# A change to a kernel

A Trainium2 kernel in Tile for eight cores. Each change is traced through the code before it is run; then its result is given, and at the end why.

## The inputs

From the reference program:

~~~python
D_MODEL = 1024
BATCH = 1
SEQ = 1024
DEPTH = 1
D_MIX = D_MODEL
HEAD_DIM = 64
D_ATTN = D_MIX // 2
N_Q_HEADS = D_ATTN // HEAD_DIM
N_KV_HEADS = 2
Q_PER_KV = N_Q_HEADS // N_KV_HEADS
WINDOW = 128
BLOCK = WINDOW
D_SSM = D_MIX - D_ATTN
SSM_GROUP = 16
N_SSM_GROUPS = D_SSM // SSM_GROUP
STATE = 64
D_KV = N_KV_HEADS * HEAD_DIM
D_IN = D_ATTN + 2 * D_KV + D_SSM
D_FF = ((8 * D_MODEL // 3 + 127) // 128) * 128
N_MOD = 9
EPS = 1e-6
kernel_name = "hybrid_swa_sinks_s5_macaron_sandwich_adaln"
~~~

The reference program's inputs, by name, type and shape, before any split over the cores:

~~~text
x: bfloat16 [1, 1024, 1024]
c: bfloat16 [1, 1024]
w_ada: bfloat16 [1, 1024, 9216]
b_ada: bfloat16 [1, 9216]
g_pre_ff1: bfloat16 [1, 1024]
g_post_ff1: bfloat16 [1, 1024]
w1_gate: bfloat16 [1, 1024, 2816]
w1_up: bfloat16 [1, 1024, 2816]
w1_down: bfloat16 [1, 2816, 1024]
g_pre_mix: bfloat16 [1, 1024]
g_post_mix: bfloat16 [1, 1024]
w_in: bfloat16 [1, 1024, 1280]
attn_sinks: bfloat16 [1, 8]
ssm_a_re: bfloat16 [1, 32, 64]
ssm_a_im: bfloat16 [1, 32, 64]
ssm_log_step: bfloat16 [1, 32]
ssm_b_re: bfloat16 [1, 32, 64, 16]
ssm_b_im: bfloat16 [1, 32, 64, 16]
ssm_c_re: bfloat16 [1, 32, 16, 64]
ssm_c_im: bfloat16 [1, 32, 16, 64]
ssm_d: bfloat16 [1, 512]
ssm_w_glu: bfloat16 [1, 512, 512]
ssm_b_glu: bfloat16 [1, 512]
g_attn_out: bfloat16 [1, 512]
g_ssm_out: bfloat16 [1, 512]
w_out: bfloat16 [1, 1024, 1024]
g_pre_ff2: bfloat16 [1, 1024]
g_post_ff2: bfloat16 [1, 1024]
w2_gate: bfloat16 [1, 1024, 2816]
w2_up: bfloat16 [1, 1024, 2816]
w2_down: bfloat16 [1, 2816, 1024]
~~~

## The kernel

This version passes the check below. Parts that the changes do not touch are left out, as marked.

~~~python
import numpy as np
import ml_dtypes
from concourse import bass, mybir
from concourse.libnrt import (
    PhysicalAddress,
    get_dma_mask_from_physical,
    logical_to_physical_core_id,
)
BF = mybir.dt.bfloat16
F32 = mybir.dt.float32
ACT = mybir.ActivationFunctionType
ALU = mybir.AluOpType
AX = mybir.AxisListType
ET = mybir.EngineType
EPS = 1e-6
NEG = -1.0e30
MAGIC = 12582912.0
TWO_PI = 6.283185
INV_2PI = 0.15915494309189535
CORES = ("core_a", "core_b", "hbm")
CHUNKS = [(0, 384), (384, 512), (896, 512)]
DCHUNKS = [(0, 4), (4, 4), (8, 3)]
MT_OF = [(0, 0), (0, 1), (0, 2)] + [(1, i) for i in range(4)] + [(2, i) for i in range(4)]
# ... lines 24 to 71 left out
def _phys(rank_global, node):
    return logical_to_physical_core_id(rank_global, node & 1, trn_type="TRN2")
def kernel(tc, ins, outs):
    with tc.manual_schedule():
        _kernel(tc, ins, outs)
def _kernel(tc, ins, outs):
    nc = tc.nc
    V, S, G, PE, SP = nc.vector, nc.scalar, nc.gpsimd, nc.tensor, nc.sync
# ... lines 80 to 85 left out
    def after(inst, dep):
        tc.add_manual_dep(
            inst.ins, dep.ins.name,
            mybir.DependencyInfo(mybir.DependencyClass.Sync, mybir.DependencyReason.DATA),
            reason="throttle",
        )
        return inst
    with (
        tc.tile_pool(name="const", bufs=1) as cp,
        tc.tile_pool(name="wts", bufs=9) as wp,
        tc.tile_pool(name="work", bufs=1) as sb,
        tc.tile_pool(name="psum", bufs=7, space=bass.MemoryType.PSUM) as pp,
        tc.tile_pool(name="psum2", bufs=1, space=bass.MemoryType.PSUM) as pp2,
    ):
        def psum():
            return pp.tile([128, 512], F32, tag="ps", name="ps")
        def flat(t):
            return t[:].rearrange("p a b -> p (a b)")
        adar1 = cp.tile([128, 128], BF, name="adar1")
        adar2 = cp.tile([128, 4, 128], BF, name="adar2")
        recv = cp.tile([128, 1024], BF, name="recv")
        kvp = cp.tile([128, 258], BF, name="kvp")
        rcv16 = cp.tile([48, 8, 512], BF, name="rcv16")
        urcv = rcv16[0:16]
        yrcv = rcv16[32:48]
        h3 = cp.tile([128, 2, 8, 128], BF, name="h3")
        x_own = cp.tile([128, 1024], BF, name="x_own")
        x_par = cp.tile([128, 1024], BF, name="x_par")
        csb = cp.tile([128, 1], BF, name="csb")
        w_ada = [wp.tile([128, 4096], BF, tag="w", name="wada")]
        S.dma_start(out=csb[:], in_=ins["c"].rearrange("o p -> p o"), allow_slow_non_contiguous=True)
        SP.dma_start(out=w_ada[0][:, 0:2048], in_=ins["w_ada"][0][:, 0:2048])
        for arm in tc.SwitchCoreId([ET.SP], n=512):
            r = int(arm.logical) % 8
            SP.dma_start(out=x_own[:], in_=ins["x"][0, r * 128 : r * 128 + 128, :])
            r ^= 1
            SP.dma_start(out=x_par[:], in_=ins["x"][0, r * 128 : r * 128 + 128, :])
        cbf = cp.tile([128, 144], BF, name="cbf")
        S.dma_start(out=cbf[:], in_=d_small[:])
        ident = cbf[:, 0:128]
        sel16 = cbf[:, 128:144]
        g1r = cp.tile([8, 128], BF, name="g1r")
        S.dma_start(out=g1r[:], in_=ins["g_pre_ff1"][0].rearrange("(j c) -> j c", c=128))
        badar = cp.tile([16, 5, 128], BF, name="badar")
        V.memset(badar[:], 0.0)
# ... lines 131 to 135 left out
        with cc_cm as cc:
# ... lines 137 to 154 left out
            for arm in tc.SwitchCoreId([ET.Pool], n=512):
                if int(arm.logical) % 8 == 0:
                    G.dma_start(
                        out=badar[:, 0:4, :],
                        in_=ins["b_ada"][0, 0:8192].rearrange("(g j c) -> j g c", j=16, c=128),
                    )
                    G.dma_start(
                        out=badar[0:8, 4, :],
                        in_=ins["b_ada"][0, 8192:9216].rearrange("(j c) -> j c", c=128),
                    )
            wps = pp2.tile([128, 512], F32, name="wps")
            def keep_warm(n):
                for _ in range(n):
                    PE.matmul(wps[:], lhsT=ident, rhs=h1[:, 0, 0:4, :], start=True, stop=True)
            big = []
            def wdma(out_ap, in_ap, dep=None, depth=2):
                inst = SP.dma_start(out=out_ap, in_=in_ap)
                if len(big) >= depth:
                    after(inst, big[-depth])
                if dep is not None:
                    after(inst, dep)
                big.append(inst)
                return inst
            def load_gu(pref, ci, dep=None, first=False):
                c0, n = CHUNKS[ci]
                tiles = []
                for nm in ("gate", "up"):
                    t = wp.tile([128, 8, n], BF, tag="w", name=f"w{nm}")
                    if first and nm == "up":
                        tiles.append(t)
                        continue
                    wdma(t[:], ins[f"{pref}_{nm}"][0, :, c0 : c0 + n].rearrange("(k p) n -> p k n", p=128), dep)
                    tiles.append(t)
                return tiles
            def load_dn(pref, ci, dep=None):
                f0, n = DCHUNKS[ci]
                t = wp.tile([128, 4, 1024], BF, tag="w", name="wdn")
                wdma(t[:, 0:n, :],
                     ins[f"{pref}_down"][0, f0 * 128 : (f0 + n) * 128, :].rearrange("(f p) n -> p f n", p=128), dep)
                return t
            w1gu = [load_gu("w1", 0, first=True)]
            eps_t = cp.tile([128, 1], F32, name="eps_t")
            V.memset(eps_t[:], EPS)
            cvec = cp.tile([128, 1], BF, name="cvec")
            adas2 = cp.tile([16, 4, 128], BF, name="adas2")
            V.memset(adas2[:], 0.0)
            rows = cp.tile([64, 128], BF, name="rows")
            V.memset(rows[:], 0.0)
            gp16 = cp.tile([16, 3, 128], BF, name="gp16")
            V.memset(gp16[:], 1.0)
            st = cp.tile([128, 80], F32, name="st")
            nst = [0]
            def stat():
                nst[0] += 1
                return st[:, nst[0] - 1 : nst[0]]
            cact = cp.tile([128, 2], F32, name="cact")
            S.activation(cact[:, 0:1], csb[:], ACT.Tanh, scale=0.5)
            V.tensor_scalar(cact[:, 1:2], cact[:, 0:1], 1.0, 0.5, ALU.add, ALU.mult)
            V.tensor_tensor(cvec[:], cact[:, 1:2], csb[:], ALU.mult)
            def ada_group(g, n):
                ps = psum()
                for j in range(n):
                    col = (g * 16 + j) * 128
                    wt = w_ada[col // 4096]
                    o = col % 4096
                    PE.matmul(ps[:, j : j + 1], lhsT=wt[:, o : o + 128], rhs=cvec[:], start=True, stop=True)
                mc_ = sb.tile([128, 16], BF, tag="mc", name="mc", bufs=4)
                V.tensor_copy(mc_[:, 0:n], ps[:, 0:n])
                return mc_
            def ada_rows(mc_, n):
                ps = psum()
                PE.matmul(ps[0:n, 0:128], lhsT=mc_[:, 0:n], rhs=ident, start=True, stop=True)
                return ps[0:n, 0:128]
            mrow = ada_rows(ada_group(0, 16), 16)
            adas1 = cp.tile([16, 128], BF, name="adas1")
            ada1_evac = V.tensor_tensor(adas1[:], mrow, badar[:, 0, :], ALU.add)
            cc.remote_dma_broadcast_einops(adar1[:], adas1[:], remote_sem=s_ada1, repeat="R j c -> S (R j) c")
            cc.wait_inc(s_ada1, 16, acquire=[adar1[:]])
            for _ in range(7):
                PE.matmul(wps[:], lhsT=ident, rhs=x_own[:, 0:512], start=True, stop=True)
            wdma(w1gu[0][1][:], ins["w1_up"][0, :, 0:384].rearrange("(k p) n -> p k n", p=128), ada1_evac)
            w1gu.append(load_gu("w1", 1))
            wdma(w_ada[0][:, 2048:4096], ins["w_ada"][0][:, 2048:4096])
            t = wp.tile([128, 4096], BF, tag="w", name="wada")
            wdma(t[:, 0:1024], ins["w_ada"][0][:, 8192:9216])
            w_ada += [None, t]
            w1gu.append(load_gu("w1", 2))
            t = wp.tile([128, 4096], BF, tag="w", name="wada")
            wdma(t[:], ins["w_ada"][0][:, 4096:8192])
            w_ada[1] = t
            w1dn = [load_dn("w1", i) for i in range(3)]
            biast = cp.tile([128, 8, 256], BF, name="biast")
            wdma(biast[:].rearrange("p a b -> p (a b)"), d_bias[:])
            win_v = ins["w_in"][0].rearrange("(k p) n -> p k n", p=128)
            stu = wp.tile([128, 8, 512], BF, tag="w", name="stu")
            wdma(stu[:], win_v[:, :, 768:1280])
            stq = wp.tile([128, 8, 512], BF, tag="w", name="stq")
            wdma(stq[:], win_v[:, :, 0:512])
            wkg = wp.tile([128, 4096], BF, tag="w", name="wkg")
            w_kv = wkg[:, 0:2048].rearrange("p (k n) -> p k n", k=8)
            w_glu = wkg[:, 2048:4096].rearrange("p (k n) -> p k n", k=4)
            wdma(w_kv, win_v[:, :, 512:768])
            wdma(w_glu, ins["ssm_w_glu"][0].rearrange("(k p) n -> p k n", p=128))
            w_o = []
            w_u = wp.tile([128, 8, 4, 8, 16], BF, tag="wu", name="w_u", bufs=1)
            w_q = wp.tile([128, 8, 4, 2, 64], BF, tag="wq", name="w_q", bufs=1)
            w2gu = []
            r0 = 0
            for nm, n in (("g_pre_ff1", 8), ("g_pre_mix", 8), ("g_pre_ff2", 8),
                          ("g_attn_out", 4), ("g_ssm_out", 4), ("ssm_b_glu", 4)):
                if nm != "g_pre_ff1":
                    G.dma_start(out=rows[r0 : r0 + n, :], in_=ins[nm][0].rearrange("(j c) -> j c", c=128))
                r0 += n
            for nm in ("ssm_a_re", "ssm_a_im"):
                G.dma_start(out=rows[r0 : r0 + 4, :].rearrange("g (t p) -> g t p", t=2),
                            in_=ins[nm][0].unsqueeze(1).to_broadcast([4, 2, 64]))
                r0 += 4
            G.dma_start(out=rows[r0 : r0 + 4, :].rearrange("m (t h) -> m t h", t=8),
                        in_=ins["ssm_d"][0].rearrange("(m h) -> m h", h=16).unsqueeze(1).to_broadcast([4, 8, 16]))
            lst = cp.tile([128, 4], BF, name="lst")
            G.dma_start(out=lst[:], in_=ins["ssm_log_step"][:].to_broadcast([128, 4]))
            fcst = cp.tile([128, 147], F32, name="fcst")
            G.dma_start(out=fcst[:], in_=d_fc[:])
            bst = cp.tile([128, 2, 4, 16], BF, name="bst")
            for hf, (na, nb) in enumerate((("ssm_b_re", "ssm_b_im"), ("ssm_b_im", "ssm_b_re"))):
                for k, nm in enumerate((na, nb)):
                    G.dma_start(out=bst[k * 64 : k * 64 + 64, hf],
                                in_=ins[nm][0].rearrange("g p h -> p g h"))
            cst = cp.tile([64, 2, 128], BF, name="cst")
            for hf, (na, nb) in enumerate((("ssm_c_re", "ssm_c_im"), ("ssm_c_im", "ssm_c_re"))):
                for k, nm in enumerate((na, nb)):
                    G.dma_start(out=cst[:, hf, k * 64 : k * 64 + 64],
                                in_=ins[nm][0].rearrange("g h p -> (g h) p"))
            for gi, nm in enumerate(("g_post_ff1", "g_post_mix", "g_post_ff2")):
                o = (0, 8, 0)[gi]
                G.dma_start(out=gp16[o : o + 8, gi, :], in_=ins[nm][0].rearrange("(j c) -> j c", c=128))
            sinkb = cp.tile([128, 8], BF, name="sinkb")
            G.dma_start(out=sinkb[:], in_=ins["attn_sinks"][:].to_broadcast([128, 8]))
            selu = cp.tile([16, 8, 128], BF, name="selu")
            G.dma_start(out=selu[:].rearrange("p a b -> p (a b)"), in_=d_selu[:])
            junk = sb.tile([128, 1024], BF, tag="junk", name="junk")
            rw = cp.tile([128, 4], F32, name="rw")
            I32 = mybir.dt.int32
            ri = cp.tile([128, 4], I32, name="ri")
            def newton(y, v, t, dst, c):
                V.tensor_scalar(t, y, y, v, ALU.mult, ALU.mult)
                V.scalar_tensor_tensor(dst, t, -c, y, ALU.add, ALU.mult)
            def rstd_steps(src, dst, col, scale=1.0):
                v, y, t = vn[:, 3 * col : 3 * col + 1], vn[:, 3 * col + 1 : 3 * col + 2], vn[:, 3 * col + 2 : 3 * col + 3]
                i_ = ri[:, col : col + 1]
                return [
                    lambda: V.tensor_scalar(v, src, scale, EPS, ALU.mult, ALU.add),
                    lambda: V.tensor_scalar(i_, v.bitcast(I32), 1, None, ALU.logical_shift_right),
                    lambda: V.tensor_scalar(y.bitcast(I32), i_, -1.0, 1597463007.0, ALU.mult, ALU.add),
                    lambda: V.tensor_scalar(t, y, y, v, ALU.mult, ALU.mult),
                    lambda: V.scalar_tensor_tensor(y, t, -3.0, y, ALU.add, ALU.mult),
                    lambda: V.tensor_scalar(t, y, y, v, ALU.mult, ALU.mult),
                    lambda: V.scalar_tensor_tensor(dst, t, -12.0, y, ALU.add, ALU.mult),
                ]
            def rstd_bits(src, dst, col=0, scale=1.0):
                for op in rstd_steps(src, dst, col, scale):
                    op()
            vn = cp.tile([128, 12], F32, name="vn")
            def rstd_act(v, dst):
                S.activation(rw[:, 2:3], v, ACT.Abs_reciprocal_sqrt)
                newton(rw[:, 2:3], v, rw[:, 3:4], dst, 3.0)
            def warm(func):
                S.activation(rw[:, 1:2], eps_t[:], func)
            def diag_of(r_ap, f):
                dg = sb.tile([128, 128], BF, tag="diag", name="diag", bufs=2)
                V.tensor_scalar(dg[:], ident, r_ap, f, ALU.mult, ALU.mult)
                return dg
# ... lines 327 to 336 left out
            def mod_cols(ps, col, src):
                PE.matmul(ps[:, col : col + 16], lhsT=src, rhs=sel16, start=True, stop=True)
                return ps[:, col : col + 16]
            a1 = cp.tile([128, 8], F32, name="a1")
            sh1 = cp.tile([128, 8], F32, name="sh1")
            gv1 = cp.tile([128, 8], F32, name="gv1")
# ... lines 343 to 364 left out
            h1 = cp.tile([128, 2, 8, 128], BF, name="h1")
# ... lines 366 to 368 left out
            def ff_gu(hT, wgu, mid=None, split=0):
                act = sb.tile([128, 11, 256], BF, tag="act", name="act", bufs=2)
                def half(ps, m, tt):
                    ci, mi = MT_OF[m]
                    for b in range(2):
                        c0 = b * 256 + tt * 128
                        for k in range(8):
                            PE.matmul(ps[:, c0 : c0 + 128], lhsT=wgu[ci][b][:, k, mi * 128 : mi * 128 + 128],
                                      rhs=hT[:, tt, k, :], start=(k == 0), stop=(k == 7))
                pre = [psum() for _ in range(split)]
                for m in range(split):
                    half(pre[m], m, 1)
                for m in range(11):
                    ci, mi = MT_OF[m]
                    if m < split:
                        ps = pre[m]
                        half(ps, m, 0)
                    else:
                        ps = psum()
                        for b in range(2):
                            for k in range(8):
                                PE.matmul(ps[:, b * 256 : b * 256 + 256],
                                          lhsT=wgu[ci][b][:, k, mi * 128 : mi * 128 + 128],
                                          rhs=hT[:, :, k, :], start=(k == 0), stop=(k == 7))
                    th = sb.tile([128, 256], F32, tag="th", name="th", bufs=2)
                    S.activation(th[:], ps[:, 0:256], ACT.Tanh, scale=0.5)
                    t1 = sb.tile([128, 256], F32, tag="t1", name="t1", bufs=2)
                    V.scalar_tensor_tensor(t1[:], th[:], 1.0, ps[:, 0:256], ALU.add, ALU.mult)
                    last_act[0] = V.tensor_tensor(act[:, m, :], t1[:], ps[:, 256:512], ALU.mult)
                    if mid is not None:
                        mid(m)
                return act
            def ff_dn(act, wdn, tt, hf, stop=True):
                ps = psum()
                for f in range(11):
                    PE.matmul(ps[:], lhsT=act[:, f, tt * 128 : tt * 128 + 128],
                              rhs=wdn[f // 4][:, f % 4, hf * 512 : hf * 512 + 512],
                              start=(f == 0), stop=(stop and f == 10))
                return ps
            HS = [slice(0, 512), slice(512, 1024)]
            def ff_down(act, wdn, sem, gaB, fill=()):
                fill = list(fill) + [None] * 4
                snd = sb.tile([128, 1024], BF, tag="snd", name="snd")
                p0, p1 = psum(), psum()
                for f0, f1 in ((0, 8), (8, 11)):
                    for hf, p_ in ((0, p0), (1, p1)):
                        for f in range(f0, f1):
                            PE.matmul(p_[:], lhsT=act[:, f, 0:128], rhs=wdn[f // 4][:, f % 4, HS[hf]],
                                      start=(f == 0), stop=(f == 10))
                    if f0 == 0 and fill[0]:
                        fill[0]()
                S.copy(snd[:, 0:512], p0[:])
                V.tensor_copy(snd[:, 512:1024], p1[:])
                p2p(lambda me: me ^ 1, recv[:], snd[:], sem)
                cc.wait_inc(sem, 16, acquire=[recv[:]])
                if fill[3]:
                    fill[3]()
                if fill[1]:
                    fill[1]()
                warm(ACT.Abs_reciprocal_sqrt)
                own = [ff_dn(act, wdn, 1, 0, False)]
                if fill[2]:
                    fill[2]()
                for c in QS[1:]:
                    ps = psum()
                    for f in range(11):
                        PE.matmul(ps[:, 0:256], lhsT=act[:, f, 128:256], rhs=wdn[f // 4][:, f % 4, c],
                                  start=(f == 0), stop=False)
                        if c.start == 512 and f == 6:
                            PE.matmul(own[0][:], lhsT=ident, rhs=recv[:, HS[0]], start=False, stop=True)
                    PE.matmul(ps[:, 0:256], lhsT=ident, rhs=recv[:, c], start=False, stop=True)
                    own.append(ps)
                own = [own[0][:], own[1][:, 0:256], own[2][:, 0:256]]
                return own
            QS = [slice(0, 512), slice(512, 768), slice(768, 1024)]
            def post_norm(srcs, sq_scale, gaB, res, x_out, xb=None, ra=None):
                g = sb.tile([128, 1024], F32, tag="f", name="g", bufs=2)
                ss = [stat() for _ in QS]
                s01, v, r = stat(), stat(), stat()
                y, t = rw[:, 2:3], rw[:, 3:4]
                for i, c in enumerate(QS):
                    S.activation(junk[:, c], srcs[i], ACT.Square, scale=sq_scale, accum_out=ss[i])
                    if i < 2:
                        V.tensor_tensor(g[:, c], srcs[i], gaB[:, c], ALU.mult)
                    if i == 1:
                        V.tensor_tensor(s01, ss[0], ss[1], ALU.add)
                if ra is None:
                    V.tensor_scalar(v, s01, ss[2], EPS, ALU.add, ALU.add)
                else:
                    ra2 = stat()
                    V.tensor_scalar(ra2, ra, ra, 0.25, ALU.mult, ALU.mult)
                    V.tensor_scalar(v, s01, ss[2], ra2, ALU.add, ALU.mult)
                    V.tensor_scalar(v, v, EPS, None, ALU.add)
                S.activation(y, v, ACT.Abs_reciprocal_sqrt)
                V.tensor_tensor(g[:, QS[2]], srcs[2], gaB[:, QS[2]], ALU.mult)
                V.tensor_scalar(t, y, y, v, ALU.mult, ALU.mult)
                if ra is not None:
                    V.tensor_scalar(y, y, ra, -0.5, ALU.mult, ALU.mult)
                V.scalar_tensor_tensor(r, t, -3.0, y, ALU.add, ALU.mult)
                for c in HS if xb is None else QS:
                    V.scalar_tensor_tensor(x_out[:, c], g[:, c], r, res[:, c], ALU.mult, ALU.add)
                if xb is None:
                    return None
                s2 = [stat() for _ in QS]
                s01, w, r2 = stat(), stat(), stat()
                for i, c in enumerate(QS):
                    S.activation(junk[:, c], x_out[:, c], ACT.Square, scale=1.0 / 32.0, accum_out=s2[i])
                V.tensor_copy(xb[:, HS[0]], x_out[:, HS[0]])
                V.tensor_tensor(s01, s2[0], s2[1], ALU.add)
                V.tensor_scalar(w, s01, s2[2], EPS, ALU.add, ALU.add)
                S.activation(y, w, ACT.Abs_reciprocal_sqrt)
                V.tensor_copy(xb[:, HS[1]], x_out[:, HS[1]])
                newton(y, w, t, r2, 3.0)
                return diag_of(r2, -0.5)
            vecs = cp.tile([128, 64], F32, name="vecs")
            GP1, GP2, GP3, GAT, GSM, BGL, ARE, AIM, DCO = 0, 8, 16, 24, 28, 32, 36, 40, 44
            fillers = {}
            def filler(m):
                def add(fn):
                    fillers.setdefault(m, []).append(fn)
                    return fn
                return add
            mcs = {}
            def ada_finish(g):
                n = 16 if g < 4 else 8
                mrow = ada_rows(mcs[g], n)
                if g == 3:
                    V.tensor_tensor(adas2[0:n, g - 1, :], mrow, badar[0:n, g, :], ALU.add)
                else:
                    gi = {1: 0, 2: 1, 4: 2}[g]
                    tmp = sb.tile([16, 128], F32, tag="tmp", name="tmp", bufs=2)
                    V.tensor_tensor(tmp[0:n, :], mrow, badar[0:n, g, :], ALU.add)
                    V.tensor_tensor(adas2[0:n, g - 1, :], tmp[0:n, :], gp16[0:n, gi, :], ALU.mult)
            for _g, _m in ((1, 4), (4, 5), (2, 8), (3, 9)):
                @filler(_m)
                def _(g=_g):
                    mcs[g] = ada_group(g, 16 if g < 4 else 8)
            for _g, _m in ((1, 8), (4, 9)):
                @filler(_m)
                def _(g=_g):
                    ada_finish(g)
            def ada_send():
                ada_finish(2)
                ada_finish(3)
                cc.remote_dma_broadcast_einops(
                    adar2[:].rearrange("p g c -> p (g c)"), adas2[:].rearrange("p g c -> p (g c)"),
                    remote_sem=s_ada2, repeat="R j f -> S (R j) f")
                cc.wait_inc(s_ada2, 16, acquire=[adar2[:]])
                for arm in tc.SwitchCoreId([ET.Pool], n=512):
                    if int(arm.logical) % 8 == 0:
                        G.memset(biast[:, :, 0:128], NEG)
            mods = {}
            gaB = {}
            def make_mods():
                ps = psum()
                mc = [mod_cols(ps, 16 * g, adar2[:, g, :]) for g in range(4)]
                for nm, gsh, osh, gsc, osc, gv in (("2", 1, 8, 2, 0, GP2), ("3", 3, 0, 3, 8, GP3)):
                    sh = cp.tile([128, 8], F32, name="sh" + nm)
                    a = cp.tile([128, 8], F32, name="a" + nm)
                    V.tensor_copy(sh[:], mc[gsh - 1][:, osh : osh + 8])
                    V.scalar_tensor_tensor(a[:], mc[gsc - 1][:, osc : osc + 8], 1.0, vecs[:, gv : gv + 8],
                                           ALU.add, ALU.mult)
                    mods[nm] = (a, sh)
            def make_gaB(nm, g, o, fac, mul=S.mul):
                t = sb.tile([128, 1024], BF, tag="gaB", name="gaB" + nm, bufs=2)
                gaB[nm] = t
                for hf in range(2):
                    ps = psum()
                    for kk in range(4):
                        j = o + hf * 4 + kk
                        PE.matmul(ps[:, kk * 128 : kk * 128 + 128],
                                  lhsT=sel16[:, j : j + 1].to_broadcast([128, 128]),
                                  rhs=adar2[:, g - 1, :], start=True, stop=True)
                    mul(t[:, HS[hf]], ps[:], fac)
            sg = fcst[:, 145:146]
            P4 = [128, 4]
            def vt(name, shape, dt=F32):
                return cp.tile(shape, dt, name=name)
            dt_, zr, fq, t4, f8, den, l1, CR, CI = (vt(n_, P4) for n_ in
                                                    ("dt_", "zr", "fq", "t4", "f8", "den", "l1", "CR", "CI"))
            NJ = 17
            T17 = [128, 4, NJ]
            mag, LR, LI, ph, pr_, phc = (vt(n_, T17) for n_ in ("mag", "LR", "LI", "ph", "pr_", "phc"))
            SINT, COST, RT = (vt(n_, [128, 4, 128]) for n_ in ("SINT", "COST", "RT"))
            BB = [128, 4, 16]
# ... lines 554 to 560 left out
            GC = vt("GC", [128, 4, 129], BF)
            GS = vt("GS", [128, 4, 129], BF)
            onesb = vt("onesb", [128, 1], BF)
            def frac(dst, src, off):
                if off:
                    V.tensor_scalar(src, src, off, None, ALU.add)
                V.tensor_scalar(dst, src, MAGIC, MAGIC, ALU.add, ALU.subtract)
                V.tensor_tensor(dst, src, dst, ALU.subtract)
            ais = vt("ais", P4)
            sgp = vt("sgp", [128, 2])
            xb = sb.tile([128, 1024], BF, tag="xb", name="xb")
            Dd = xb[:, 0:512].rearrange("p (a b) -> p a b", a=4)
            cb = fcst[:, 17:145].unsqueeze(1).to_broadcast([128, 4, 128])
            cph = sb.tile([128, 4, 128], F32, tag="xr", name="cph")
            def frac_g(dst, src):
                G.tensor_scalar(dst, src, MAGIC, MAGIC, ALU.add, ALU.subtract)
                G.tensor_tensor(dst, src, dst, ALU.subtract)
            @filler(2)
            def _():
# ... lines 580 to 588 left out
                V.tensor_copy(fq[:], pr_[:, :, 0])
                G.tensor_tensor(cph[:], cb, f8[:].unsqueeze(2).to_broadcast([128, 4, 128]), ALU.mult)
                frac_g(SINT[:], cph[:])
            @filler(3)
            def _():
                jb = fcst[:, 0:NJ].unsqueeze(1).to_broadcast(T17)
                V.tensor_tensor(mag[:], jb, zr[:].unsqueeze(2).to_broadcast(T17), ALU.mult)
                V.tensor_tensor(ph[:], jb, fq[:].unsqueeze(2).to_broadcast(T17), ALU.mult)
                frac(pr_[:], ph[:], 0.0)
            @filler(4)
            def _():
                V.tensor_scalar(phc[:], pr_[:], 0.25, None, ALU.add)
                frac(LR[:], phc[:], 0.0)
                V.tensor_scalar(sgp[:, 1:2], sg, -TWO_PI, None, ALU.mult)
            @filler(5)
            def _():
                V.tensor_scalar(cph[:], SINT[:], 0.25, None, ALU.add)
                frac_g(COST[:], cph[:])
                ar, ai = vecs[:, ARE : ARE + 4], vecs[:, AIM : AIM + 4]
                V.tensor_tensor(den[:], ar, ar, ALU.mult)
                V.tensor_tensor(t4[:], ai, ai, ALU.mult)
                V.tensor_tensor(den[:], den[:], t4[:], ALU.add)
                V.reciprocal(den[:], den[:])
                V.tensor_scalar(ais[:], ai, sg, None, ALU.mult)
                V.tensor_scalar(bgl[:], vecs[:, BGL : BGL + 4], 0.5, None, ALU.mult)
            @filler(6)
            def _():
                ps = psum()
                for hf in range(2):
                    PE.matmul(ps[:, hf * 64 : hf * 64 + 64], lhsT=cst[:, hf, :], rhs=cbf[0:64, 0:64],
                              start=True, stop=True)
                V.tensor_scalar(C1[:].rearrange("p g h -> p (g h)"), ps[:, 0:64], sg, None, ALU.mult)
                V.tensor_scalar(C2[:].rearrange("p g h -> p (g h)"), ps[:, 64:128], sg, None, ALU.mult)
            @filler(7)
            def _():
                S.activation(mag[:], mag[:], ACT.Exp)
                S.activation(LI[:], pr_[:], ACT.Sin, scale=sgp[:, 1:2])
                S.activation(LR[:], LR[:], ACT.Sin, scale=TWO_PI)
                S.activation(SINT[:], SINT[:], ACT.Sin, scale=sgp[:, 1:2])
                S.activation(COST[:], COST[:], ACT.Sin, scale=TWO_PI)
                warm(ACT.Tanh)
                G.tensor_tensor(LR[:], LR[:], mag[:], ALU.mult)
                G.tensor_tensor(LI[:], LI[:], mag[:], ALU.mult)
                ar = vecs[:, ARE : ARE + 4]
                G.tensor_scalar(l1[:], LR[:, :, 1], -1.0, None, ALU.add)
                G.tensor_tensor(CR[:], l1[:], ar, ALU.mult)
                G.tensor_tensor(t4[:], LI[:, :, 1], ais[:], ALU.mult)
                G.tensor_tensor(CR[:], CR[:], t4[:], ALU.subtract)
                G.tensor_tensor(CR[:], CR[:], den[:], ALU.mult)
                G.tensor_tensor(CI[:], LI[:, :, 1], ar, ALU.mult)
                G.tensor_tensor(t4[:], l1[:], ais[:], ALU.mult)
                G.tensor_tensor(CI[:], CI[:], t4[:], ALU.add)
                G.tensor_tensor(CI[:], CI[:], den[:], ALU.mult)
                crb = CR[:].unsqueeze(2).to_broadcast(BB)
                cib = CI[:].unsqueeze(2).to_broadcast(BB)
                G.tensor_tensor(BB1[:], bst[:, 0], crb, ALU.mult)
                G.tensor_tensor(tb[:], bst[:, 1], cib, ALU.mult)
                G.tensor_tensor(BB1[:], BB1[:], tb[:], ALU.add)
                G.tensor_tensor(BB2[:], bst[:, 1], crb, ALU.mult)
                G.tensor_tensor(tb[:], bst[:, 0], cib, ALU.mult)
                G.tensor_tensor(BB2[:], BB2[:], tb[:], ALU.subtract)
            xs = cp.tile([128, 512], F32, name="xs")
            gs = cp.tile([128, 512], F32, name="gs")
            SH = [128, 4, 8, 16]
            def cprod(E, tmp, dst, L0, X, Y, op):
                ta, tb_ = (t.rearrange("p (g j h) -> p g j h", g=4, j=8) for t in tmp)
                E.tensor_tensor(ta, LR[:, :, L0 : L0 + 8].unsqueeze(3).to_broadcast(SH),
                                X[:].unsqueeze(2).to_broadcast(SH), ALU.mult)
                E.tensor_tensor(tb_, LI[:, :, L0 : L0 + 8].unsqueeze(3).to_broadcast(SH),
                                Y[:].unsqueeze(2).to_broadcast(SH), ALU.mult)
                E.tensor_tensor(dst, ta, tb_, op)
            def run_fillers(m):
                for fn in fillers.get(m, ()):
                    fn()
            act1 = ff_gu(h1, w1gu, run_fillers, 2)
            def fill_a():
                V.memset(Bpad[:], 0.0)
                V.memset(CLp[:, :, 0:7, :], 0.0)
                V.tensor_copy(Bpad[:, :, 112:128], BB1[:])
                V.tensor_copy(CLp[:, :, 7, :], C1[:])
                cprod(V, (xs[:], gs[:]), CLp[:, :, 8:16, :], 1, C1, C2, ALU.add)
                for k in range(4):
                    S.copy(w_u[:, k], stu[:, k, :].rearrange("p (s m a) -> p m s a", s=8, m=4))
            def fill_b():
                mark = G.memset(onesb[:], 1.0)
                for hf in range(2):
                    t = wp.tile([128, 4, 1024], BF, tag="w", name="w_o")
                    wdma(t[:], ins["w_out"][0, hf * 512 : hf * 512 + 512, :].rearrange("(k p) n -> p k n", p=128), mark)
                    w_o.append(t)
                w2gu.append(load_gu("w2", 0))
                G.memset(GC[:, :, 0:1], 0.0)
                G.memset(GS[:, :, 0:1], 0.0)
                pt = sb.tile([128, 1024], F32, tag="f", name="pt", bufs=2)
                ptm = (pt[:, HS[0]], pt[:, HS[1]])
                cprod(G, ptm, W1T[:, 0], 9, BB1, BB2, ALU.add)
                cprod(G, ptm, W1T[:, 1], 9, BB2, BB1, ALU.subtract)
                G.tensor_copy(RT[:], mag[:, :, 8:9].to_broadcast([128, 4, 128]))
                G.memset(RT[:, :, 0:1], 0.0)
                for k in range(4, 8):
                    S.copy(w_u[:, k], stu[:, k, :].rearrange("p (s m a) -> p m s a", s=8, m=4))
                cprod(V, (xs[:], gs[:]), CLs[:], 1, C2, C1, ALU.subtract)
                V.tensor_tensor(Dd, ident.unsqueeze(1).to_broadcast([128, 4, 128]),
                                vecs[:, DCO : DCO + 4].unsqueeze(2).to_broadcast([128, 4, 128]), ALU.mult)
                for k in range(8):
                    V.tensor_copy(w_q[:, k], stq[:, k, :].rearrange("p (v i d) -> p i v d", v=2, i=4))
            def fill_c():
                make_mods()
                make_gaB("1", 1, 0, 0.25 * -0.5)
            W1 = vt("W1", [128, 2, 4, 128], BF)
            kvo = cp.tile([128, 258], BF, name="kvo")
            G.memset(kvo[:], 1.0)
            own = ff_down(act1, w1dn, s_f1, None, (ada_send, fill_b, fill_c, fill_a))
            x1 = cp.tile([128, 1024], F32, name="x1")
            MT = vt("MT", [128, 4, 128], BF)
            psmt = psum()
            for g in range(4):
                for tj in range(8):
                    PE.matmul(psmt[:, g * 128 : g * 128 + 128],
                              lhsT=Bpad[:, g, 112 - 16 * tj : 240 - 16 * tj],
                              rhs=CLp[:, g, 7 - tj : 15 - tj, :], start=(tj == 0), stop=False)
                PE.matmul(psmt[:, g * 128 : g * 128 + 128], lhsT=Dd[:, g, :], rhs=ident, start=False, stop=True)
            psw = []
            for v in range(2):
                ps = psum()
                for g in range(4):
                    PE.matmul(ps[:, g * 128 : g * 128 + 128],
                              lhsT=W1T[:, v, g].rearrange("p a b -> p (a b)"), rhs=ident, start=True, stop=True)
                psw.append(ps)
            keep_warm(11)
            dg = post_norm(own, 1.0 / 64.0, gaB["1"], x_own, x1, xb)
            h2 = cp.tile([128, 8, 128], BF, name="h2")
            modulate_T(xb, dg, lambda k: h2[:, k, :], *mods["2"])
            keep_warm(4)
            S.copy(flat(MT), psmt[:])
            uT = cp.tile([128, 512], BF, name="uT")
            for hf in range(2):
                ps = psum()
                for m in (2 * hf, 2 * hf + 1):
                    for k in range(8):
                        wv = w_u[:, k, m].rearrange("p s a -> p (s a)")
                        PE.matmul(ps[:, (m % 2) * 128 : (m % 2) * 128 + 128], lhsT=wv, rhs=h2[:, k, :],
                                  start=(k == 0), stop=(k == 7))
                if hf == 0:
                    V.tensor_copy(uT[:, 0:256], ps[:, 0:256])
                else:
                    S.copy(uT[:, 256:512], ps[:, 0:256])
            cc.remote_dma_broadcast_einops(urcv, uT[:], remote_sem=s_u, rearrange="R (S a) f -> S a R f")
            cc.wait_inc(s_u, 16, acquire=[urcv])
            V.tensor_copy(W1[:, 0].rearrange("p a b -> p (a b)"), psw[0][:])
            ps = psum()
            for k in range(8):
                PE.matmul(ps[:, 0:128], lhsT=w_kv[:, k, 0:128], rhs=h2[:, k, :], start=(k == 0), stop=(k == 7))
            for k in range(8):
                PE.matmul(ps[:, 128:256], lhsT=h2[:, k, :], rhs=w_kv[:, k, 128:256], start=(k == 0), stop=(k == 7))
            S.copy(kvo[:, 0:128], ps[:, 0:128])
            S.copy(kvo[:, 128:258].rearrange("p (v d) -> p v d", v=2)[:, :, 0:64],
                   ps[:, 128:256].rearrange("p (v d) -> p v d", v=2))
            S.copy(W1[:, 1].rearrange("p a b -> p (a b)"), psw[1][:])
            p2p(lambda me: (me + 1) % 8, kvp[:], kvo[:], s_kv, n_eng=8)
            cc.wait_inc(s_kv, 8, acquire=[kvp[:]])
            qT = cp.tile([128, 4, 128], BF, name="qT")
            ps = psum()
            for i in range(4):
                for k in range(8):
                    wv = w_q[:, k, i].rearrange("p v d -> p (v d)")
                    PE.matmul(ps[:, i * 128 : i * 128 + 128], lhsT=wv, rhs=h2[:, k, :],
                              start=(k == 0), stop=(k == 7))
            S.mul(flat(qT), ps[:], 0.125)
            make_gaB("2", 2, 8, -0.5)
            p = sb.tile([128, 8, 256], BF, tag="act", name="p", bufs=2)
            ngm = cp.tile([128, 8], F32, name="ngm")
            nsk = cp.tile([128, 8], F32, name="nsk")
            den8 = cp.tile([128, 8], F32, name="den8")
            es = cp.tile([128, 8], F32, name="es")
            V.tensor_scalar(nsk[:], sinkb[:], -1.0, None, ALU.mult)
            def scores_mm(hh):
                ps = psum()
                PE.matmul(ps[:], lhsT=ident, rhs=biast[:, hh * 2 : hh * 2 + 2, :].rearrange("p a b -> p (a b)"),
                          start=True, stop=False)
                for e in range(2):
                    h = hh * 2 + e
                    kv, i = h // 4, h % 4
                    lo = kv * 64
                    PE.matmul(ps[:, e * 256 + 128 : e * 256 + 256], lhsT=qT[lo : lo + 64, i, :],
                              rhs=kvo[lo : lo + 64, 0:128], start=False, stop=False)
                    PE.matmul(ps[:, e * 256 : e * 256 + 128], lhsT=qT[lo : lo + 64, i, :],
                              rhs=kvp[lo : lo + 64, 0:128], start=False, stop=(e == 1))
                return ps
            def scores_red(hh, ps):
                sl = slice(hh * 2, hh * 2 + 2)
                V.tensor_reduce(ngm[:, sl], ps[:].rearrange("p (e j) -> p e j", e=2), AX.X, ALU.max, negate=True)
            def scores_max(hh, ps):
                sl = slice(hh * 2, hh * 2 + 2)
                if hh:
                    scores_red(hh, ps)
                V.tensor_tensor(ngm[:, sl], ngm[:, sl], nsk[:, sl], ALU.min)
            def scores_exp(hh, ps):
                for e in range(2):
                    h = hh * 2 + e
                    S.activation(p[:, h, :], ps[:, e * 256 : e * 256 + 256], ACT.Exp,
                                 bias=ngm[:, h : h + 1])
            U = cp.tile([128, 4, 128], BF, name="U")
            def sel_mm(hf):
                psu = psum()
                for m in (2 * hf, 2 * hf + 1):
                    for tj in range(8):
                        rv = urcv[:, :, m * 128 + tj : m * 128 + 128 : 8]
                        PE.matmul(psu[:, (m % 2) * 128 : (m % 2) * 128 + 128], lhsT=selu[:, tj, :], rhs=rv,
                                  start=(tj == 0), stop=(tj == 7))
                return (V.tensor_copy if hf == 0 else S.copy)(flat(U)[:, hf * 256 : hf * 256 + 256], psu[:, 0:256])
            pT = sb.tile([128, 8, 2, 128], BF, tag="act", name="pT", bufs=2)
            def p_transpose(hh, copy):
                ps = psum()
                for e in range(2):
                    for jb_ in range(2):
                        PE.matmul(ps[:, (e * 2 + jb_) * 128 : (e * 2 + jb_) * 128 + 128],
                                  lhsT=p[:, hh * 2 + e, jb_ * 128 : jb_ * 128 + 128], rhs=ident,
                                  start=True, stop=True)
                copy(pT[:, hh * 2 : hh * 2 + 2].rearrange("p a b c -> p (a b c)"), ps[:])
            psx = []
            for hf in range(2):
# ... lines 810 to 825 left out
            xr = sb.tile([128, 512], F32, tag="xr", name="xr")
            yg = cp.tile([128, 4, 128], BF, name="yg")
            ysn = cp.tile([128, 8, 4, 16], BF, name="ysn")
            psyt = []
            def to_tokens(hf):
                ps = psyt[0] if hf else psum()
                psyt.append(ps)
                for m in (2 * hf, 2 * hf + 1):
                    PE.matmul(ps[:, m * 128 : m * 128 + 128], lhsT=yg[:, m, :], rhs=ident, start=True, stop=True)
                ysv = ps[:, hf * 256 : hf * 256 + 256].rearrange("p (m j h) -> p j m h", m=2, j=8)
                if hf:
                    scores_red(0, sps[0])
                V.tensor_copy(ysn[:, :, 2 * hf : 2 * hf + 2, :], ysv)
            cs_ = [slice(0, 256), slice(256, 512)]
            gsl = [slice(0, 2), slice(2, 4)]
            def rot(hf):
                c = cs_[hf]
                V.tensor_tensor(xr[:, c], psx[hf][:, 0:256], flat(COST)[:, c], ALU.mult)
                V.tensor_tensor(xs[:, c], psx[hf][:, 256:512], flat(SINT)[:, c], ALU.mult)
            def rot_add(hf):
                c = cs_[hf]
                V.tensor_tensor(xr[:, c], xr[:, c], xs[:, c], ALU.subtract)
            def scan(hf):
                c = cs_[hf]
                V.tensor_tensor_scan(gs[:, c], flat(RT)[:, c], xr[:, c], 0.0, ALU.mult, ALU.add)
            def unrot(hf):
                gs3 = gs[:, cs_[hf]].rearrange("p (a b) -> p a b", a=2)
                V.tensor_tensor(GC[:, gsl[hf], 1:129], gs3, COST[:, gsl[hf], :], ALU.mult)
                (G if hf == 0 else V).tensor_tensor(GS[:, gsl[hf], 1:129], gs3, SINT[:, gsl[hf], :], ALU.mult)
# ... lines 855 to 886 left out
            yT = cp.tile([128, 4, 128], BF, name="yT")
# ... lines 888 to 900 left out
            p_transpose(1, V.tensor_copy)
            p_transpose(2, S.copy)
            p_transpose(3, S.copy)
            psg = psum()
            for o in range(4):
                for k in range(4):
                    PE.matmul(psg[:, o * 128 : o * 128 + 128], lhsT=w_glu[:, k, o * 128 : o * 128 + 128],
                              rhs=yT[:, k, :], start=(k == 0), stop=(k == 3))
            thg = xs[:].rearrange("p (a b) -> p a b", a=4)
            sT = cp.tile([128, 4, 128], BF, name="sT")
            sq = cp.tile([128, 4, 128], BF, name="sq")
# ... lines 912 to 924 left out
            at = cp.tile([128, 8, 64], BF, name="at")
# ... lines 926 to 930 left out
            for kv in range(2):
                hs = slice(kv * 4, kv * 4 + 4)
                V.tensor_tensor(at[:, hs, :], avs[kv][:, :, 0:64],
                                den8[:, hs].unsqueeze(2).to_broadcast([128, 4, 64]), ALU.mult)
            for k in range(4):
                for hf in range(2):
# ... lines 937 to 940 left out
            vv, yy, tt, rr = (cp.tile([128, 2], F32, name=n_) for n_ in ("vv", "yy", "tt", "rr"))
# ... lines 942 to 948 left out
            aT = cp.tile([128, 4, 128], BF, name="aT")
# ... lines 950 to 957 left out
            mixa = sb.tile([128, 1024], F32, tag="f", name="mixa", bufs=2)
# ... lines 959 to 966 left out
            mixf = sb.tile([128, 1024], F32, tag="f", name="mixf", bufs=2)
# ... lines 968 to 973 left out
            x2 = cp.tile([128, 1024], F32, name="x2")
# ... lines 975 to 981 left out
            def mid2(m):
                if m < 3:
                    w2dn.append(load_dn("w2", m, last_act[0]))
                if m == 5:
                    make_gaB("3", 4, 0, 0.25 * -0.5)
# ... lines 987 to 990 left out
        fins = [wp.tile([128, 4, 1024], BF, tag="w", name="fin") for _ in range(2)]
# ... lines 992 to 1013 left out
~~~

## The check

Each version is built for the chip and then run in the instruction-level simulator with its race detector on. The run must end, and the outputs must be finite and agree with the reference within bounds. A version can fail by a data race, a semaphore race, a deadlock, NaN or inf, wrong values, a read of memory that it has not written, or a refusal by the build. The simulator fills memory that was never written with NaN and refuses most reads of bytes that still belong to an earlier tile. Tile gives a tile its slot at its first write; tiles of one tag take their slots in the order in which the code first writes them, while other ready work may be reordered; a deadlock over slots is found when the kernel is built.

## Change 1, to the kernel above

~~~diff
--- before.py
+++ after.py
@@ -249,15 +249,10 @@
             stu = wp.tile([128, 8, 512], BF, tag="w", name="stu")
             wdma(stu[:], win_v[:, :, 768:1280])
             stq = wp.tile([128, 8, 512], BF, tag="w", name="stq")
-            wdma(stq[:], win_v[:, :, 0:512])
             wkg = wp.tile([128, 4096], BF, tag="w", name="wkg")
             w_kv = wkg[:, 0:2048].rearrange("p (k n) -> p k n", k=8)
             w_glu = wkg[:, 2048:4096].rearrange("p (k n) -> p k n", k=4)
-            wdma(w_kv, win_v[:, :, 512:768])
-            wdma(w_glu, ins["ssm_w_glu"][0].rearrange("(k p) n -> p k n", p=128))
             w_o = []
-            w_u = wp.tile([128, 8, 4, 8, 16], BF, tag="wu", name="w_u", bufs=1)
-            w_q = wp.tile([128, 8, 4, 2, 64], BF, tag="wq", name="w_q", bufs=1)
             w2gu = []
             r0 = 0
             for nm, n in (("g_pre_ff1", 8), ("g_pre_mix", 8), ("g_pre_ff2", 8),
@@ -427,9 +422,9 @@
                     fill[1]()
                 warm(ACT.Abs_reciprocal_sqrt)
                 own = [ff_dn(act, wdn, 1, 0, False)]
-                if fill[2]:
-                    fill[2]()
                 for c in QS[1:]:
+                    if c.start == 768 and fill[2]:
+                        fill[2]()
                     ps = psum()
                     for f in range(11):
                         PE.matmul(ps[:, 0:256], lhsT=act[:, f, 128:256], rhs=wdn[f // 4][:, f % 4, c],
@@ -667,10 +662,11 @@
                 V.tensor_copy(Bpad[:, :, 112:128], BB1[:])
                 V.tensor_copy(CLp[:, :, 7, :], C1[:])
                 cprod(V, (xs[:], gs[:]), CLp[:, :, 8:16, :], 1, C1, C2, ALU.add)
-                for k in range(4):
-                    S.copy(w_u[:, k], stu[:, k, :].rearrange("p (s m a) -> p m s a", s=8, m=4))
             def fill_b():
                 mark = G.memset(onesb[:], 1.0)
+                wdma(w_kv, win_v[:, :, 512:768], mark)
+                wdma(stq[:], win_v[:, :, 0:512], mark)
+                wdma(w_glu, ins["ssm_w_glu"][0].rearrange("(k p) n -> p k n", p=128))
                 for hf in range(2):
                     t = wp.tile([128, 4, 1024], BF, tag="w", name="w_o")
                     wdma(t[:], ins["w_out"][0, hf * 512 : hf * 512 + 512, :].rearrange("(k p) n -> p k n", p=128), mark)
@@ -684,13 +680,9 @@
                 cprod(G, ptm, W1T[:, 1], 9, BB2, BB1, ALU.subtract)
                 G.tensor_copy(RT[:], mag[:, :, 8:9].to_broadcast([128, 4, 128]))
                 G.memset(RT[:, :, 0:1], 0.0)
-                for k in range(4, 8):
-                    S.copy(w_u[:, k], stu[:, k, :].rearrange("p (s m a) -> p m s a", s=8, m=4))
                 cprod(V, (xs[:], gs[:]), CLs[:], 1, C2, C1, ALU.subtract)
                 V.tensor_tensor(Dd, ident.unsqueeze(1).to_broadcast([128, 4, 128]),
                                 vecs[:, DCO : DCO + 4].unsqueeze(2).to_broadcast([128, 4, 128]), ALU.mult)
-                for k in range(8):
-                    V.tensor_copy(w_q[:, k], stq[:, k, :].rearrange("p (v i d) -> p i v d", v=2, i=4))
             def fill_c():
                 make_mods()
                 make_gaB("1", 1, 0, 0.25 * -0.5)
@@ -725,7 +717,7 @@
                 ps = psum()
                 for m in (2 * hf, 2 * hf + 1):
                     for k in range(8):
-                        wv = w_u[:, k, m].rearrange("p s a -> p (s a)")
+                        wv = stu[:, k, :].rearrange("p (s m a) -> p m s a", s=8, m=4)[:, m]
                         PE.matmul(ps[:, (m % 2) * 128 : (m % 2) * 128 + 128], lhsT=wv, rhs=h2[:, k, :],
                                   start=(k == 0), stop=(k == 7))
                 if hf == 0:
@@ -750,7 +742,7 @@
             ps = psum()
             for i in range(4):
                 for k in range(8):
-                    wv = w_q[:, k, i].rearrange("p v d -> p (v d)")
+                    wv = stq[:, k, :].rearrange("p (v i d) -> p i v d", v=2, i=4)[:, i]
                     PE.matmul(ps[:, i * 128 : i * 128 + 128], lhsT=wv, rhs=h2[:, k, :],
                               start=(k == 0), stop=(k == 7))
             S.mul(flat(qT), ps[:], 0.125)
~~~

### Trace

1. Hunks in order.
 - Hunk 1: the early loads of `stq` and `wkg` (`w_kv`, `w_glu`) go, and the tiles `w_u` (tag "wu") and `w_q` (tag "wq") go. Tag "w", 9 slots.
 - Hunk 2: `fill[2]` (that is `fill_c`) moves from before the `QS[1:]` loop into it, at `c.start == 768`. PSUM tag "ps", 7 banks.
 - Hunk 3: `fill_a` loses four copies into `w_u`. `fill_b` gains three loads: `w_kv`, `stq`, `w_glu`.
 - Hunk 4: `fill_b` loses the remaining copies into `w_u` and `w_q`.
 - Hunks 5 and 6: the u and q matmuls take `lhsT` as strided views of `stu` and `stq`.

2. Names and first writes in `fill_b`. `w_kv` and `w_glu` are still sliced from `wkg` before any write, and `win_v` is still defined above. Are all bytes written before a read? `wdma(w_kv, win_v[:, :, 512:768], mark)` writes `wkg` columns 0 to 2047 (8 × 256). The `w_glu` load writes columns 2048 to 4095 (4 × 512). `wdma(stq[:], win_v[:, :, 0:512], mark)` fills 8 × 512. The readers are the kv matmuls, the q matmuls and `psg`, all later in the code than `ff_down(...)`, which runs `fill_b`. Tile draws DMA-to-PE dependencies from tile accesses. Every read byte has a writer under its own name.

3. Does the dependency on `mark` close a cycle? `mark = G.memset(onesb[:], 1.0)` writes a constant on Pool and reads none of these loads. In `wdma`, `w_kv` also waits for `big[-2]`, which is the `biast` load because `big` ends with `biast, stu`. `stq` waits for `stu`, `w_glu` for `w_kv`, and the first `w_o` for `stq`. Each edge points backward, so the chain is acyclic.

4. Slots of tag "w", by first write: 1 `w_ada[0]`; 2, 3 `w1gu[0]` gate and up; 4, 5 `w1gu[1]`; 6 the 8192:9216 `wada`; 7, 8 `w1gu[2]`; 9 `w_ada[1]`; 10–12 `w1dn`; 13 `stu`; 14 `wkg`; 15 `stq`; 16, 17 `w_o`; 18, 19 `w2gu[0]`. The old order had `stq` at 14 and `wkg` at 15. Tile n needs n − 9 earlier tiles released.
 - Tile 10 needs one release: gate/up chunk 0 is last read at m = 2 of `ff_gu`.
 - Tile 14 needs five, and tile 18 needs nine. Tiles 1 to 9 are all released by the end of `act1` and its fillers: group 1 at m = 4, group 4 at m = 5, groups 2 and 3 at m = 8 and 9. None of those readers needs tile 14 or later.
 - Tile 19 needs ten. `stu` can no longer be the tenth early, because its reader is now the u matmul.

5. So tile 19 needs a `w1dn` tile. Can that tile be released while tile 19 waits? The `w1dn` readers are the p0/p1 loops, `ff_dn(act, wdn, 1, 0, False)` and the two `QS[1:]` trips. These read `act`, `w1dn`, `recv` and `ident`. `fill_c`, between the trips, reads `adar2`, `sel16` and `vecs`. No operand comes from tiles 14 to 19. The u-path that needs `stu` and the later tiles follows in code. These readers stand after the `fill_b` write in the code, but they are on PE, and ready work may proceed while the SP load waits for its slot. The exchange filling `recv` is called before `fill_b`; the body of `p2p` is left out. The printed lines give no cycle.

6. Tiles after 19 (`w2gu` chunks 1 and 2, `w2dn`, `fins`): 20 and 21 take the other two `w1dn` slots, 22 and 23 need `stu` and `stq`, 24 needs `wkg` or another release. The readers of `stu`, `stq` and `wkg` depend on `h2` and `yT`, and not on FF2 weights in any printed line. Where chunks 1 and 2 are loaded is left out. The longer lives only delay those loads.

7. Moved `fill_c`. `QS[1:]` starts at 512 and then 768, so the condition fires exactly once, after `own[1]` is appended. Does it leave a bank held for ever? Write order is now own0, own1, mods, gaB half 0, gaB half 1, own2, `psmt`, psw0, psw1. Long-lived banks number own 3 + `psmt` 1 + psw 2 = 6 of 7. The mods bank is freed by V reads and the gaB banks by `S.mul`, neither of which needs a later bank. `p0` and `p1` are freed by copies issued before. psw1 is the ninth write of this run and needs two of the three transients freed, which happens without it. No slot cycle.

8. Accumulation across the move. own[0] is completed at f == 6 of the 512 trip by `rhs=recv[:, HS[0]], start=False, stop=True`, before `fill_c`. own[1] closes with its `stop=True` matmul before `fill_c` too. The starts in `make_mods` and `make_gaB` go to other banks, and the PSUM page says a first matmul clears written-bits only in its own bank. The partial sums survive.

9. Who reads the results of `fill_c`? `gaB["1"]` is first used in `post_norm(own, ..., gaB["1"], ...)` and `mods["2"]` in `modulate_T`, both after `ff_down` returns. The dictionaries are filled by then. When `fill[2]` is None the guard skips it; the second call's fill list is left out.

10. The u weights. The row of 512 is split s = 8, m = 4, a = 16, with steps 64, 16, 1. `[:, m]` gives [128, 8, 16] with steps 64 and 1, offset 16m. For m = 0: 0–15, 64–79, up to 448–463. For m = 3: 48–63, up to 496–511. The removed copy placed exactly those at `w_u[:, k, m]` in (s a) order. So output partition s·16 + a is unchanged.

11. The q weights. (v i d) = 2 × 4 × 64, steps 256, 64, 1. For i = 0: 0–63 and 256–319; for i = 3: 192–255 and 448–511. That is the (v d) order of `w_q[:, k, i]`. `qT` is unchanged, so values agree.

12. Is a three-dimensional stationary view legal? It has 128 partitions from dim 0 and 128 columns in two element steps inside one partition's row. The SBUF page of the Trainium skill describes an operand as one start address with several step/count pairs, with later dims stepping inside the partition. bf16 starts at multiples of 2 bytes. The fast weight load bounds the column step, and steps of 64 and 256 are inside that bound; how it splits a two-step column pattern, the skill does not say. No stated rule refuses it.

13. Removed copies: they were the only printed readers of `stu` and `stq`, and the PE reads replace them. The removed copies carried no explicit semaphore or `after`. `xs`, `gs`, `Dd` and `xb` keep their writers. Space shrinks by two tiles.

14. Weighing. Index order, first writes, banks and slot releases all close. The riskiest new access is the strided `lhsT` of step 10, closed by its dim 0 partitions and 128 in-row columns; tile 19's wait is next, closed by the `w1dn` readers needing no later load. The forecast is a pass, with leftover doubt on builder rules for the weight view and on left-out exchange code.

Verdict before the run: it passes the check (chance of passing: 85 in 100).

### Result

The version was refused by the build.

~~~text
AssertionError: matmul: the stationary operand (lhsT) lowers to [[4096, 128], [64, 8], [1, 16]], which must be a [K, M] pattern with exactly one free dimension (got 3 dims including the partition dim); slice or rearrange lhsT so its free dims merge (the compiler back end: "RHS AP can only have one free dimension")
~~~

## Trying a fix

The build refuses a stationary operand of [4096, 128], [64, 8], [1, 16]. A row of `stu` holds 8 × 512 = 4096 elements. `[:, m]` leaves s = 8 at step 64 and a = 16 at step 1, which cannot merge. The changed `wv = stu[...]` line set it off; the q view, 2 at step 256 and 64 at step 1, has the same slip behind it. A repair must supply one free dimension and keep the output partitions. For q, two 64-column slices do so, with outputs at partitions 0 and 64, reading `stq` directly. For u, 16-column pieces would start outputs at multiples of 16, while column tiles start at 0, 32, 64 or 96. Its regrouping copy into `w_u` therefore has to return. `w_q` stays away, as do the early loads.

~~~diff
--- before.py
+++ after.py
@@ -254,4 +254,5 @@
             w_glu = wkg[:, 2048:4096].rearrange("p (k n) -> p k n", k=4)
             w_o = []
+            w_u = wp.tile([128, 8, 4, 8, 16], BF, tag="wu", name="w_u", bufs=1)
             w2gu = []
             r0 = 0
@@ -663,4 +664,6 @@
                 V.tensor_copy(CLp[:, :, 7, :], C1[:])
                 cprod(V, (xs[:], gs[:]), CLp[:, :, 8:16, :], 1, C1, C2, ALU.add)
+                for k in range(4):
+                    S.copy(w_u[:, k], stu[:, k, :].rearrange("p (s m a) -> p m s a", s=8, m=4))
             def fill_b():
                 mark = G.memset(onesb[:], 1.0)
@@ -681,4 +684,6 @@
                 G.tensor_copy(RT[:], mag[:, :, 8:9].to_broadcast([128, 4, 128]))
                 G.memset(RT[:, :, 0:1], 0.0)
+                for k in range(4, 8):
+                    S.copy(w_u[:, k], stu[:, k, :].rearrange("p (s m a) -> p m s a", s=8, m=4))
                 cprod(V, (xs[:], gs[:]), CLs[:], 1, C2, C1, ALU.subtract)
                 V.tensor_tensor(Dd, ident.unsqueeze(1).to_broadcast([128, 4, 128]),
@@ -718,5 +723,5 @@
                 for m in (2 * hf, 2 * hf + 1):
                     for k in range(8):
-                        wv = stu[:, k, :].rearrange("p (s m a) -> p m s a", s=8, m=4)[:, m]
+                        wv = w_u[:, k, m].rearrange("p s a -> p (s a)")
                         PE.matmul(ps[:, (m % 2) * 128 : (m % 2) * 128 + 128], lhsT=wv, rhs=h2[:, k, :],
                                   start=(k == 0), stop=(k == 7))
@@ -742,8 +747,9 @@
             ps = psum()
             for i in range(4):
-                for k in range(8):
-                    wv = stq[:, k, :].rearrange("p (v i d) -> p i v d", v=2, i=4)[:, i]
-                    PE.matmul(ps[:, i * 128 : i * 128 + 128], lhsT=wv, rhs=h2[:, k, :],
-                              start=(k == 0), stop=(k == 7))
+                for v in range(2):
+                    for k in range(8):
+                        wv = stq[:, k, v * 256 + i * 64 : v * 256 + i * 64 + 64]
+                        PE.matmul(ps[v * 64 : v * 64 + 64, i * 128 : i * 128 + 128], lhsT=wv, rhs=h2[:, k, :],
+                                  start=(k == 0), stop=(k == 7))
             S.mul(flat(qT), ps[:], 0.125)
             make_gaB("2", 2, 8, -0.5)
~~~

Both operands now have one free dimension. `w_u` takes back 8192 bytes per partition, less than the two tiles the first version held, and releases `stu` early again. The q groups for v = 0 and 1 write different quadrants, and each finishes before the next opens there, so no start clears an open sum. The remaining risk is a builder rule for outputs starting at partition 64, or a fault hidden behind the refusal. A pass is expected. Chance of passing: 85 in 100.

The patched version passed the check.

The run confirms that the build takes both operands and that the values agree; it was not run on a chip. The patch cures the fault. It gives up the direct read of `stu`, and the q matmuls go from 32 to 64. That the copy "therefore has to return" is too strong: 16-column pieces would start outputs off the column tiles, but a load in (m s a) order was not tried. No run tested the q split alone.

## Why change 1 failed

The rule that decides the case comes from the builder: outside DoubleRow, a stationary operand is a [K, M] pattern with one free dimension. The general form of an SBUF operand, several step/count pairs, does not widen it. Before the change the copies into `w_u` and `w_q` put each group of 128 columns side by side, so every `wv` merged into one run. No run shows the q view refused alone.

On a chip. The build refuses this version, so no program exists and nothing reaches a chip.

The trace in hindsight. Step 12 went wrong. It asked whether the view is legal and closed on "No stated rule refuses it", taking the SBUF page's general account of several step/count pairs as permission for a stationary operand. Step 14 then closed the riskiest access on the same ground. Step 10 had already worked out the steps and counts that the message objects to, and step 11 those of the q view.

The printed code held strong hints. The removed `S.copy(w_u[:, k], ...)` and `V.tensor_copy(w_q[:, k], ...)` did nothing to the values but reorder them, and each old `wv` merged its dims into one before the matmul. The other printed `lhsT` operands whose pattern can be read are one run or a broadcast, while moving operands such as `urcv[:, :, m * 128 + tj : m * 128 + 128 : 8]` do take two free dims. The TensorE page also describes fast weight load with a single column step.

Step 13 calls the copies the only printed readers of `stu` and `stq`, which is right, but did not ask why they existed. Step 5 has a small slip: of the `w1dn` readers that it lists, the p0/p1 loops stand before the `fill_b` write in the code, not after it. The refusal does not turn on that.

To carry over. When a change drops a reordering copy and feeds a matmul's stationary operand from a strided view, write out that view's step/count pairs and check that the free dims merge into one; outside DoubleRow this builder refuses two, whatever general access patterns allow.
